# A change to a kernel

A Trainium2 kernel in raw Bass. Each change is traced through the code before it is run; then its result is given, and at the end why.

## The inputs

From the reference program:

~~~python
D_MODEL = 1024
BATCH = 1
SEQ = 256
DEPTH = 2
GRID_W = 64
HEAD_DIM = 64
A_Q_HEADS = 8
A_KV_HEADS = 2
A_GROUP = A_Q_HEADS // A_KV_HEADS
B_HEADS = 4
B_V_DIM = 2 * HEAD_DIM
A_WIDTH = A_Q_HEADS * HEAD_DIM
B_WIDTH = B_HEADS * B_V_DIM
A_Q_COLS = A_Q_HEADS * HEAD_DIM
A_KV_COLS = A_KV_HEADS * HEAD_DIM
B_QK_COLS = 2 * B_HEADS * HEAD_DIM
B_V_COLS = B_HEADS * B_V_DIM
IN_COLS = A_Q_COLS + 2 * A_KV_COLS + 2 * B_QK_COLS + B_V_COLS
N_BRANCH = 2
D_FF = 2816
Q_BLOCK = 128
ROPE_THETA = 10000.0
ROPE_AXIS_DIM = HEAD_DIM // 2
N_ADA = 9
EPS = 1e-6
CTX_LEN = 256
MIX_HALF = D_MODEL // 2
RET_HEADS = 4
RET_DV = MIX_HALF // RET_HEADS
RET_DK = RET_DV // 2
RET_DECAY_BASE = 5
GLA_HEADS = 4
GLA_DV = MIX_HALF // GLA_HEADS
GLA_DK = GLA_DV // 2
GLA_GATE_RANK = 16
GLA_GATE_TAU = 16.0
SCAN_CHUNK = 64
RET_QK = RET_HEADS * RET_DK
RET_V = RET_HEADS * RET_DV
GLA_QK = GLA_HEADS * GLA_DK
GLA_V = GLA_HEADS * GLA_DV
ATT_HEAD_DIM = 64
ATT_Q_HEADS = D_MODEL // ATT_HEAD_DIM
def setup_inputs(seed=0):
    out = dict(first_inputs(seed))
    for name, value in second_inputs(seed + 1).items():
        if name != "x":
            out[name + "_2"] = value
    return out
def setup_inputs(seed=0):
    import zlib
    import numpy as np
    out = dict(_drawn_inputs(seed))
    spreads = {}
    factors = {'ada_b': 4.479,
     'norm_g': 7.278,
     'qk_g': 8.0,
     'lam_p': 8.0,
     'subln_g': 8.0,
     'b_gate': 24.742,
     'final_g': 2.777,
     'ev_gla_gk_b_2': 8.0,
     'ev_gla_norm_g_2': 91.068,
     'od_sink_2': 34.157,
     'ev_ret_theta_2': 6.468}
    for name, (base, spread) in spreads.items():
        noise = np.random.default_rng([zlib.crc32(name.encode()), seed]).standard_normal(out[name].shape)
        drawn = base * np.exp(spread * noise) if base else spread * noise
        out[name] = __import__('jax').numpy.asarray(drawn.astype(out[name].dtype))
    for name, factor in factors.items():
        out[name] = (out[name] * factor).astype(out[name].dtype)
    return out
~~~

## The kernel

This version passes the check below. Parts that the changes do not touch are left out, as marked.

~~~python
from contextlib import ExitStack
import numpy as np
import concourse.bass as bass
from concourse import mybir
F32 = mybir.dt.float32
F32R = mybir.dt.float32r
ALU = mybir.AluOpType
ACT = mybir.ActivationFunctionType
AX_X = mybir.AxisListType.X
P = 128
T = 256
D = 1024
KB = D // P
CH = 2048
RING = 3
# ... lines 16 to 18 left out
BODIES = 5
# ... lines 20 to 22 left out
def shape_constants():
    i = np.arange(P)
    t = np.arange(T)
    ident = np.eye(P)
    ones = np.ones((P, P))
# ... lines 28 to 42 left out
    cols = np.zeros((P, 8))
# ... lines 44 to 51 left out
    row, col = t // 64, t % 64
# ... lines 53 to 69 left out
        self.sem, self.name, self.book, self.count = sem, name, book, 0
    def next(self, key):
        self.count += 1
        self.book[self.name, key] = self.count
        return 1
# ... lines 75 to 78 left out
    def at(self, key):
        if self.book["known"]:
            return self.book[self.name, key]
        return 1
def program(nc, A, out_ap, book):
    ctx = ExitStack()
    with ctx:
        def sb(name, shape, dt=F32):
            return ctx.enter_context(nc.sbuf_tensor(name, shape, dt))
        def sem(name):
            return ctx.enter_context(nc.semaphore(name))
# ... lines 90 to 98 left out
        hid = sb("hid", [P, 3, 2, T])
        resx = sb("resx", [P, KB, T])
        resc = sb("resc", [P, KB, T])
        nraw = sb("nraw", [P, KB, T])
# ... lines 103 to 105 left out
        pcol = sb("pcol", [P, 512])
        cact = sb("cact", [P, 3, KB])
        mcol = sb("mcol", [P, 38 * KB])
        ecol = sb("ecol", [P, 160])
        arena = sb("arena", [P, 47 * 256])
        R = ctx.enter_context(nc.psum_tensor("R", [P, 4, 512], F32))
        Y = ctx.enter_context(nc.psum_tensor("Y", [P, 4, 512], F32))
# ... lines 113 to 115 left out
        ident, ones = K("ident"), K("ones")
# ... lines 117 to 119 left out
        def part(at, blocks, width=T):
# ... lines 121 to 167 left out
        def ec(name, k=0, n=None):
            a, w = ecol_at[name]
            return ecol[:, a + k:a + k + (w - k if n is None else n)]
        stat = ecol[:, 80:160]
        def ada(l, v):
            return (A["ada_w"], l, v, 0, row_at["ada_b"] + 72 * l + 8 * v, ("ada", l, v))
# ... lines 174 to 199 stand in the diff
                  ("odc", 2), ("odx", 6), ("odo", 4), ("M1", 32)]
# ... lines 201 to 209 left out
        ff0 = {name: i for i, name in enumerate(("F0", "F1", "F2", "F3", "Mc", "M0", "M1"))}
        chunk_landed = [sem(f"chunk_landed{i}") for i in range(RING)]
# ... lines 212 to 217 stand in the diff
        table_landed = signal("table_landed")
        x_landed = sem("x_landed")
        lrw_landed = signal("lrw_landed")
        out_landed = sem("out_landed")
        pe_out = signal("pe_out")
        act_out = signal("act_out")
        dve_out = signal("dve_out")
# ... lines 225 to 228 left out
        START = 1
# ... lines 230 to 255 left out
        def _(sp):
# ... lines 257 to 268 left out
            def load(n, src, i=0, shape=(8, 256)):
                if n >= RING or not isinstance(i, int):
                    sp.wait_ge(lo_done, START + n - RING + 1 + 6 * i)
                dst = stage[:, n % RING, :].rearrange("p (a b) -> p a b", a=shape[0])
                sp.dma_start(dst, src).then_inc(chunk_landed[n % RING], 16)
            def cols(w, j, width=256):
# ... lines 275 to 329 left out
            table_load(1, (dve_out.sem, dve_out.at("table_free")))
# ... lines 331 to 344 left out
            sp.wait_ge(act_out.sem, act_out.at("out"))
            sp.dma_start(out_ap.rearrange("b (a p) d -> p (b a) d", p=P),
                         nraw[:].rearrange("p b t -> p (b t)").rearrange("p (a d) -> p a d", a=2)).then_inc(out_landed, 16)
            sp.wait_ge(out_landed, 16)
        @block.gpsimd
        def _(pool):
            def mod_load(m, w, l, v, i=0):
                for q in range(4):
                    c = 4 * m + q
                    if c >= 2:
# ... lines 355 to 372 stand in the diff
            fences = [0]
            def fence(last):
# ... lines 375 to 377 left out
            def product(out, w, k, m, rhs, s, first_mm, last_mm, hidden=None):
                hi = whi[:, s, w:w + P]
                lo = wlo[:, s, w:w + P]
# ... lines 381 to 384 left out
            def up_chunk(n, bank, i=0):
                pe.wait_ge(lo_done, START + n + 1 + 6 * i)
                for f in range(2):
                    for k in range(8):
                        last = product(bank[:, f * T:f * T + T], k * 256 + f * P, k, f,
                                       (xhi[:, k, :], xlo[:, k, :]), n % RING, k == 0, k == 7)
                last.then_inc(chunk_used, 1)
            def down_chunk(n, slot, i, opens):
                pe.wait_ge(lo_done, START + n + 1 + 6 * i)
                for d in range(8):
                    for f in range(2):
                        last = product(Y[:, d // 2, (d % 2) * T:(d % 2) * T + T], f * 1024 + d * P, f, d,
                                       (hhi[:, slot, f, :], hlo[:, slot, f, :]), n % RING,
                                       opens and f == 0 and d % 2 == 0, False)
# ... lines 399 to 421 stand in the diff
                    mm(Y[:, b, :], K("cols")[:, 3:4].to_broadcast([P, P]), base[:, 0:512], start=True, stop=False,
                       skip_group_check=True)
# ... lines 424 to 452 stand in the diff
                    for k in range(4 * h, 4 * h + 4):
                        last = mm(R[:, bank, 0:T], matrix, src[:, k, :], start=k == 0, stop=k == 7)
                last.then_inc(pe_out.sem, pe_out.next((key, "sum")))
            def mean_sums(key, src):
                pe.wait_ge(dve_out.sem, dve_out.at((key, "r")))
# ... lines 458 to 460 left out
            def rms_stat(key):
                column_sums(key, nraw)
# ... lines 463 to 465 left out
            def transpose(out, src, n=P):
                return nc.tensor.transpose(out, src, ident[0:n, 0:n])
            nparam = 16 * (len(rows) + 4)
            pe.wait_ge(param_landed, nparam)
            pe.wait_ge(dve_out.sem, dve_out.at("rows_clear"))
# ... lines 471 to 474 left out
            for s, (src, res) in enumerate(((arena[:, 2048:4096], resx), (nraw[:].rearrange("p b t -> p (b t)"), resc))):
# ... lines 476 to 480 left out
                last.then_inc(pe_out.sem, pe_out.next(("turned", s)))
                pe.wait_ge(act_out.sem, act_out.at(("turned", s)))
            small = arena[0:1, 1024:1024 + 536]
# ... lines 484 to 490 stand in the diff
                pe.wait_ge(x_split.sem, x_split.at(("in", l)))
                for c in range(9):
# ... lines 493 to 498 stand in the diff
                       start=True, stop=True).then_inc(pe_out.sem, pe_out.next(("hsum", l, g)))
                pe.wait_ge(drained.sem, drained.at(("in", l, 8)))
# ... lines 501 to 507 left out
                for g, (a, w) in enumerate(((0, 2), (2, 2), (4, 1))):
                    pe.wait_ge(dve_out.sem, dve_out.at(("normed", l, g)))
                    mm(Y[:, g, 0:w * T], K("rot"), proj[:, a:a + w, :].rearrange("p b t -> p (b t)"),
                       start=True, stop=True).then_inc(pe_out.sem, pe_out.next(("rot", l, g)))
                pe.wait_ge(dve_out.sem, dve_out.at(("roped", l, 2)))
# ... lines 513 to 518 left out
                turned = nraw[:].rearrange("p b t -> p (b t)")
# ... lines 520 to 522 left out
                def scores(s):
                    hp, qt = s // 2, s % 2
                    if s >= 2:
                        pe.wait_ge(act_out.sem, act_out.at(("exp", l, s - 2)))
# ... lines 527 to 583 left out
                for c in range(4):
# ... lines 585 to 587 left out
                    if c == 2:
                        pe.wait_ge(x_split.sem, x_split.at(("branch_b", l)))
                        pe.wait_ge(dve_out.sem, dve_out.at(("mixed", l, 0)))
                    if c == 3:
                        pe.wait_ge(dve_out.sem, dve_out.at(("mixed", l, 1)))
                    pe.wait_ge(lo_done, START + n + c + 1)
                    for f in range(4):
                        bank = R[:, 2 * (c % 2) + f // 2, (f % 2) * T:(f % 2) * T + T]
# ... lines 596 to 598 left out
                    last.then_inc(chunk_used, 1)
# ... lines 600 to 602 left out
            def even(which):
                e = EVEN
                proj, vtok = e["proj"], e["vtok"]
                E = EVEN
# ... lines 607 to 609 left out
                for d in range(2):
                    for k in range(8):
                        last = mm(R[0:16, 3, d * T:(d + 1) * T], e["lrw"][:, k, 16 * d:16 * d + 16], nraw[:, k, :],
                                  start=k == 0, stop=k == 7, skip_group_check=True)
                last.then_inc(pe_out.sem, pe_out.next(("lr", which)))
                for c in range(12):
# ... lines 616 to 621 stand in the diff
                            for t in range(2):
                                mm(Y[:, d, t * T:(t + 1) * T], E["lr"][:, d, t * P:(t + 1) * P], e["gkw"][:, d, :],
                                   start=t == 0, stop=False, skip_group_check=True)
                                last = mm(Y[:, d, t * T:(t + 1) * T], ones[0:1, :], e["gkb"][:, d, :],
                                          start=False, stop=True, skip_group_check=True)
                        last.then_inc(pe_out.sem, pe_out.next(("z", which)))
                pe.wait_ge(drained.sem, drained.at(("ev", which, 11)))
                pe.wait_ge(act_out.sem, act_out.at(("la", which)))
                for g in range(4):
                    kind, hh = g // 2, g % 2
                    for t in range(2):
# ... lines 633 to 636 left out
                pe.wait_ge(act_out.sem, act_out.at(("vt", which)))
                def head_out(u):
                    return Y[:, 2 + (u // 2) % 2, :]
                def decays(u):
                    kind, blk, d = u // 4, (u // 2) % 2, u % 2
                    if kind == 1:
                        pe.wait_ge(dve_out.sem, dve_out.at(("la", which)))
                        if u >= 5:
                            pe.wait_ge(act_out.sem, act_out.at(("ee", which, u - 1)))
# ... lines 646 to 649 left out
                def intra(u):
                    b = u % 2
                    pe.wait_ge(dve_out.sem, dve_out.at(("dec", which, u)))
# ... lines 653 to 725 left out
            def odd():
                O = ODD
# ... lines 728 to 743 left out
                for g in range(5):
                    bank = R[:, g % 2, :] if g != 4 else R[:, 0, :]
# ... lines 746 to 795 left out
                values(15)
                n = first["odo"]
# ... lines 798 to 831 stand in the diff
            mlp("M1")
            ln_stat("lx3", resx)
            pe.wait_ge(dve_out.sem, dve_out.at("final"))
# ... lines 835 to 839 left out
        def _(act):
            links = [0]
            def link(ins):
                links[0] += 1
                ins.then_inc(act_chain, 1)
                act.wait_ge(act_chain, links[0])
            f = nc.scalar.activation
            def done(ins, key):
                ins.then_inc(act_out.sem, act_out.next(key))
            def conv(n, i=0):
# ... lines 850 to 853 left out
                if n >= RING:
                    act.wait_ge(chunk_used, n - RING + 1 + 6 * i)
                nc.scalar.copy(whi[:, s, :], stage[:, s, :]).then_inc(hi_done, 1)
            def gate_act(name, func, j, bank, slot, used, i=0, per=2):
                pr = pair0[name]
                act.wait_ge(chunk_used, used + 1 + 6 * i)
                back = 2 if name[0] == "F" else 3
                if pr + j - back + 1 > 0 or not isinstance(i, int):
                    act.wait_ge(hidden_ready, START + pr + j - back + 1 + per * i)
                f(hid[:, slot, :, :].rearrange("p f t -> p (f t)"), bank, func).then_inc(act_done, 1)
            def hidden_hi(name, j, slot, i=0, per=2):
                pr = pair0[name]
                act.wait_ge(gated_done, START + pr + j + 1 + per * i)
                last = first[name] + (4 + 3 * (j - 2) if name[0] == "F" else 2 + 2 * (j - 3)) + 1
                if j >= 1 and last > 0:
                    act.wait_ge(chunk_used, last + 6 * i)
                nc.scalar.copy(hhi[:, slot, :, :], hid[:, slot, :, :]).then_inc(hidhi_done, 1)
            def ffn(name):
# ... lines 872 to 885 stand in the diff
            def mlp(name):
                n = first[name]
                conv(n + 2)
                gate_act(name, ACT.Relu, 0, R[:, 0, :], 0, n, 0, 3)
                hidden_hi(name, 0, 0, 0, 3)
                def body(b):
# ... lines 892 to 898 stand in the diff
                    with act.Fori(0, BODIES - 1) as b:
                        body(b)
                    body(BODIES - 1)
                else:
                    with act.Fori(0, BODIES) as b:
                        body(b)
# ... lines 905 to 911 stand in the diff
                return f(out, out, ACT.Exp, scale=-0.5)
            def split_hi(key, blocks=KB, at=0, src=None):
                src = nraw if src is None else src
                for h in range(blocks // 4):
                    act.wait_ge(dve_out.sem, dve_out.at((key, "n", h)))
                    done(nc.scalar.copy(xhi[:, at + 4 * h:at + 4 * h + 4, :], src[:, 4 * h:4 * h + 4, :]), (key, "xhi", h))
            def rms(key):
                squares(key, resx, lambda h: (key, "res", h))
                act.wait_ge(pe_out.sem, pe_out.at((key, "sum")))
# ... lines 921 to 923 left out
            def ln(key):
                squares(key, nraw, lambda h: (key, "centered", h))
                act.wait_ge(pe_out.sem, pe_out.at((key, "sum")))
                done(inv_root(rstd, R[:, 0, 0:T], D, eps5), (key, "rstd"))
            act.wait_ge(dve_out.sem, dve_out.at("pcol"))
            done(f(cact[:].rearrange("p a k -> p (a k)"), pcol[:, 0:24], ACT.Silu), "cact")
            for s, res in enumerate((resx, resc)):
                act.wait_ge(pe_out.sem, pe_out.at(("turned", s)))
                done(nc.scalar.copy(res[:].rearrange("p b t -> p (b t)").rearrange("p (b t) -> p b t", b=4), Y[:]), ("turned", s))
            act.wait_ge(dve_out.sem, dve_out.at("lamdot"))
            done(f(stat[0:1, 0:4], stat[0:1, 0:4], ACT.Exp), "lamexp")
            act.wait_ge(dve_out.sem, dve_out.at("small"))
# ... lines 936 to 939 left out
            def mixer(l):
# ... lines 941 to 962 left out
                turned = nraw[:].rearrange("p b t -> p (b t)")
                pt_a = turned[:, 0:1024].rearrange("p (h k q) -> p (h k) q", h=2, k=2)
                pt_d = turned[:, 1024:1536].rearrange("p (k q) -> p k q", k=2)
                def exps(s):
# ... lines 967 to 969 left out
                    for h in range(2):
                        f(pa[:, h, :], R[:, 2 + s % 2, h * T:(h + 1) * T], ACT.Exp, scale=SCALE,
                          bias=stat[:, o + 4 + h:o + 5 + h], accum_out=stat[:, o + 8 + h:o + 9 + h])
                    for h in range(2):
                        last = f(pd[:, h, :], pd[:, h, :], ACT.Exp, scale=SCALE,
                                 bias=stat[:, o + 6 + h:o + 7 + h], accum_out=stat[:, o + 10 + h:o + 11 + h])
# ... lines 976 to 992 left out
                for s in range(8):
# ... lines 994 to 998 left out
                    for h in range(2):
                        last = f(gates[:, 2 * s + h, :], R[:, 0, h * T:(h + 1) * T], ACT.Sigmoid,
                                 bias=pc("b_gate", 16 * l + 2 * s + h))
# ... lines 1002 to 1021 left out
            def even(which):
                E = EVEN
# ... lines 1024 to 1078 left out
            def odd():
                O = ODD
                split_hi("odc")
                n = first["odc"]
                for c in range(2):
                    conv(n + c + 2)
                    act.wait_ge(chunk_used, n + c + 1)
                    dst = O["k" if c == 0 else "v"][:, :, T:2 * T]
# ... lines 1087 to 1090 left out
                for c in range(6):
                    conv(n + c + 2)
                    act.wait_ge(chunk_used, n + c + 1)
                    dst = O["q"][:, 2 * c:2 * c + 2, :] if c < 4 else O["k" if c == 4 else "v"][:, :, 0:T]
# ... lines 1095 to 1100 left out
                def exps(h):
                    o = 20 * (h % 2)
                    act.wait_ge(dve_out.sem, dve_out.at(("odmax", h)))
                    for qt in range(2):
                        f(O["p"][h % 2][:, qt, :], R[:, qt, :], ACT.Exp, scale=SCALE,
                          bias=stat[:, o + 2 + qt:o + 3 + qt], accum_out=stat[:, o + 6 + qt:o + 7 + qt])
# ... lines 1107 to 1164 left out
        def _(dve):
            v = nc.vector
            links = [0]
            def link(ins):
                links[0] += 1
                ins.then_inc(dve_chain, 1)
                dve.wait_ge(dve_chain, links[0])
            def done(ins, key):
                ins.then_inc(dve_out.sem, dve_out.next(key))
            def own(key):
                dve.wait_ge(dve_out.sem, dve_out.at(key))
            def conv(n, i=0):
                if isinstance(i, int) and n + 6 * i >= NCH:
                    return
# ... lines 1179 to 1213 stand in the diff
                dve.wait_ge(hidhi_done, pair0[name] + j + 1 + per * i)
                v.tensor_tensor(hlo[:, slot, :, :], hid[:, slot, :, :], hhi[:, slot, :, :].bitcast(F32), ALU.subtract) \
# ... lines 1216 to 1255 stand in the diff
                    body(BODIES - 1)
# ... lines 1257 to 1272 stand in the diff
                                                  scalar=gain(k), in1=res[:, k, :], op0=ALU.mult, op1=ALU.add)
                    if k % 4 == 3:
                        done(last, (key, "res", k // 4))
            def wide(ap, blocks=KB):
                return ap.unsqueeze(1).to_broadcast([P, blocks, T])
            def affine(key, src, scale, shift, dst=None):
                dst = nraw if dst is None else dst
# ... lines 1280 to 1283 left out
            def split_lo(key, src=None, at=0, blocks=KB, split_key=None):
                src = nraw if src is None else src
                for h in range(blocks // 4):
                    dve.wait_ge(act_out.sem, act_out.at((key, "xhi", h)))
# ... lines 1288 to 1293 stand in the diff
                                                in1=pc("norm_g", 24 * l + 8 * i, 8), op0=ALU.add, op1=ALU.mult))
                dve.wait_ge(act_out.sem, act_out.at((key, "rstd")))
                if key == "n6":
                    for k in range(KB):
# ... lines 1298 to 1304 left out
            def ln(key, res, layer, i):
# ... lines 1306 to 1317 left out
                dve.wait_ge(act_out.sem, act_out.at((key, "rstd")))
# ... lines 1319 to 1327 left out
            for i, count in enumerate((lo_done, gated_done, hidden_ready, act_done)):
                v.memset(stat[:, 72 + i:73 + i], 0.0).then_inc(count, START)
# ... lines 1330 to 1333 left out
            done(v.tensor_copy(pcol[:], R[:, 0, :]), "pcol")
# ... lines 1335 to 1342 left out
            dve.wait_ge(act_out.sem, act_out.at("lamexp"))
# ... lines 1344 to 1351 left out
            v.tensor_copy(ec("neglam"), R[:, 2, 0:2])
            dve.wait_ge(act_out.sem, act_out.at("lg"))
# ... lines 1354 to 1379 stand in the diff
                    dve.wait_ge(act_out.sem, act_out.at(("hrstd", l, g)))
                    gain = pcol[:, row_at["qk_g", l, a // 4]:row_at["qk_g", l, a // 4] + 1]
                    done(v.scalar_tensor_tensor(out=words(proj[:, a:a + w, :]), in0=words(proj[:, a:a + w, :]), scalar=gain,
                                                in1=words(part(23 + a, w)), op0=ALU.mult, op1=ALU.mult), ("normed", l, g))
# ... lines 1384 to 1402 left out
                def normalise(s):
                    pa, pd = prob(s)
                    o = 20 * (s % 2)
                    dve.wait_ge(act_out.sem, act_out.at(("exp", l, s)))
# ... lines 1407 to 1430 left out
                for c in range(4):
                    conv(n + c + 2)
                    dve.wait_ge(chunk_used, n + c + 1)
                    for b in range(2):
                        k = 4 * (c % 2) + 2 * b
                        bank = R[:, 2 * (c % 2) + b, :].rearrange("p (f t) -> p f t", f=2)
# ... lines 1437 to 1448 left out
                dve.wait_ge(chunk_used, n + 8)
# ... lines 1450 to 1459 left out
            def even(which, res):
                E = EVEN
                proj = E["proj"]
                ci = 1 if which == "x" else 2
                modulated(("ev", which), res, ci, 0, 0)
# ... lines 1465 to 1470 stand in the diff
                        done(v.scalar_tensor_tensor(out=la, in0=Y[:, 0:2, :], scalar=0.0, in1=la, op0=ALU.min, op1=ALU.subtract),
                             ("la", which))
                dve.wait_ge(act_out.sem, act_out.at(("vt", which)))
# ... lines 1474 to 1480 left out
                def decays(u):
                    kind, blk, d, b = u // 4, (u // 2) % 2, u % 2, u % 2
                    q, k = proj[:, 12 * kind + blk, :], proj[:, 12 * kind + 2 + blk, :]
                    dve.wait_ge(act_out.sem, act_out.at(("ee", which, u)))
# ... lines 1485 to 1499 left out
                def scan(u):
# ... lines 1501 to 1508 left out
                    for i, c in enumerate(order):
# ... lines 1510 to 1512 left out
                        dst = sp[:, order[i + 1], :] if i < 3 else E["fin"][:, u, :]
# ... lines 1514 to 1541 left out
                v.tensor_scalar(res[:], res[:], ALPHA, None, ALU.mult).then_inc(dve_chain, 1)
# ... lines 1543 to 1546 left out
                dve.wait_ge(chunk_used, n + 4)
                residual("l" + which + "0", res, lambda k: mc(("mod", 0, 2, ci), k))
# ... lines 1549 to 1555 stand in the diff
                O = ODD
                modulated("odc", resc, 2, 1, 0)
# ... lines 1558 to 1560 left out
                dve.wait_ge(chunk_used, n + 2)
# ... lines 1562 to 1670 left out
~~~

## The check

Each version is built for the chip and then run in the instruction-level simulator with its race detector on. The run must end, and the outputs must be finite and agree with the reference within bounds. A version can fail by a data race, a semaphore race, a deadlock, NaN or inf, wrong values, a read of memory that it has not written, or a refusal by the build. The simulator fills memory that was never written with NaN and refuses most reads of bytes that still belong to an earlier tile. The race detector takes semaphore waits and drains, with what follows from them, as order. Queue order serves between TensorE's matmuls and transposes, except in the row-tile case below; on another engine it does not order a compute instruction's write after an earlier compute instruction's read, whatever the distance. It also counts as data races, when nothing orders them, two engines on one PSUM bank and 32-partition quadrant, reads included; two matmuls from different row tiles of one tiling mode into one bank and quadrant; and two Pool instructions in which different Q7 cores both read or both write the same 16 partitions, the cores being counted from each operand's start partition. A wait on an engine's compute instruction covers its earlier compute instructions. Most reads of SBUF or PSUM bytes last written under another tensor's name are refused, padding included.

## Change 1, to the kernel above

~~~diff
--- before.py
+++ after.py
@@ -174,26 +174,29 @@
         def wmod(l, v, which):
             return (A["w_mod_2"], l, v, which, row_at["b_mod"] + 48 * l + 8 * v, ("mod", l, v, which))
         MODS = {
-            "start": ([ada(0, 0), ada(0, 1)], [], []),
-            "F0": ([ada(0, 2)], [ada(0, v) for v in range(3, 8)], [ada(0, 8)]),
-            "F1": ([ada(1, 0)], [ada(1, v) for v in range(1, 6)], [ada(1, 6)]),
-            "F2": ([ada(1, 7)], [wmod(0, v, 1) for v in range(5)], [ada(1, 8)]),
-            "F3": ([wmod(0, 5, 1)], [wmod(0, v, 2) for v in range(5)], [wmod(0, 5, 2)]),
-            "Mc": ([wmod(1, 5, 1)], [wmod(1, v, 1) for v in range(5)], [wmod(1, 0, 2)]),
-            "M0": ([wmod(1, 1, 2)], [], []),
-            "M1": ([], [], []),
+            "start": ([ada(0, 0), ada(0, 1)], []),
+            "F0": ([ada(0, 2)], [ada(0, v) for v in range(3, 8)]),
+            "in0": ([ada(0, 8), ada(1, 0)], []),
+            "F1": ([ada(1, 1)], [ada(1, v) for v in range(2, 7)]),
+            "F2": ([ada(1, 7)], [wmod(0, v, 1) for v in range(5)]),
+            "in1": ([ada(1, 8), wmod(0, 5, 1)], []),
+            "F3": ([wmod(1, 5, 1)], [wmod(0, v, 2) for v in range(5)]),
+            "evx": ([wmod(1, 0, 2), wmod(1, 1, 2)], []),
+            "Mc": ([wmod(0, 5, 2)], [wmod(1, v, 1) for v in range(5)]),
         }
         mod_first, mod_col, m = {}, {}, 0
         for phase in MODS:
             mod_first[phase] = m
-            for v in MODS[phase][0] + MODS[phase][1] + MODS[phase][2]:
+            for v in MODS[phase][0] + MODS[phase][1]:
                 mod_col[v[5]] = m
                 m += 1
         NMOD = m
         def mc(key, k=0, n=1):
             a = mod_col[key] * KB + k
             return mcol[:, a:a + n]
-        macc = arena[:, 0:7 * 1024].rearrange("p (v n) -> p v n", v=7)
+        macc_arena = arena[:, 43 * 256:47 * 256]
+        macc_even = hid[:].rearrange("p s f t -> p (s f t)")[:, 0:1024]
+        macc_of = lambda phase: macc_even if phase == "evx" else macc_arena
         PHASES = [("F0", 33), ("in0", 9), ("gate0", 8), ("out0", 8), ("F1", 33),
                   ("F2", 33), ("in1", 9), ("gate1", 8), ("out1", 8), ("F3", 33),
                   ("evc", 12), ("evoc", 4), ("evx", 12), ("evox", 4), ("Mc", 32), ("M0", 32),
@@ -212,6 +215,8 @@
         hi_done, lo_done, chunk_used = sem("hi_done"), sem("lo_done"), sem("chunk_used")
         mod_landed = [sem("mod_landed0"), sem("mod_landed1")]
         mod_step = sem("mod_step")
+        mod_turned = sem("mod_turned")
+        mod_taken = sem("mod_taken")
         act_done, gated_done = sem("act_done"), sem("gated_done")
         hidhi_done, hidden_ready = sem("hidhi_done"), sem("hidden_ready")
         param_landed = sem("param_landed")
@@ -355,18 +360,14 @@
                         pool.wait_ge(mod_step, 2 * (c - 1) + 8 * i)
                     src = w[l].rearrange("(k p) n -> p k n", p=P)[:, 2 * q:2 * q + 2, bass.ds(v * 1024, 1024)]
                     pool.dma_start(modw[:, c % 2, :].rearrange("p (a b) -> p a b", a=2), src).then_inc(mod_landed[c % 2], 16)
-            for phase, (pro, loop, epi) in MODS.items():
+            for phase, (single, loop) in MODS.items():
                 m = mod_first[phase]
-                for w, l, v, _, _, _ in pro:
+                for w, l, v, _, _, _ in single:
                     mod_load(m, w, l, v)
                     m += 1
                 if loop:
                     with pool.Fori(0, len(loop)) as i:
                         mod_load(m, loop[0][0], loop[0][1], i + loop[0][2], i)
-                    m += len(loop)
-                for w, l, v, _, _, _ in epi:
-                    mod_load(m, w, l, v)
-                    m += 1
         @block.tensor
         def _(pe):
             mm = nc.tensor.matmul
@@ -399,23 +400,28 @@
                 last.then_inc(chunk_used, 1)
             def ffn(name):
                 n, pr = first[name], pair0[name]
+                def up_gate(j, n, i=0):
+                    pe.wait_ge(act_done, START + pr + j + 2 * i)
+                    up_chunk(n, R[:, 0, :], i)
                 def up(j, n, i=0):
-                    s = j % 2
-                    if pr + j >= 2 or not isinstance(i, int):
-                        pe.wait_ge(act_done, START + pr + j - 1 + 2 * i)
-                        pe.wait_ge(gated_done, START + pr + j - 1 + 2 * i)
-                    up_chunk(n, R[:, 2 * s, :], i)
-                    up_chunk(n + 1, R[:, 2 * s + 1, :], i)
+                    pe.wait_ge(gated_done, START + pr + j + 2 * i)
+                    up_chunk(n, R[:, 1, :], i)
                 def down(j, n, i=0):
                     pe.wait_ge(hidden_ready, START + pr + j + 1 + 2 * i)
                     down_chunk(n, j % 2, i, False)
                 pe.wait_ge(x_split.sem, x_split.at(name))
-                up(0, n)
+                up_gate(0, n)
+                up(0, n + 1)
                 zero_y()
+                m = mod_first[name] + len(MODS[name][0]) - 1
                 with pe.Fori(0, BODIES) as b:
                     for j in range(2):
-                        up(1 + j, n + 2 + 3 * j, b)
+                        up_gate(1 + j, n + 2 + 3 * j, b)
+                        if j == 0:
+                            turn_mod(name, m, b)
+                        up(1 + j, n + 3 + 3 * j, b)
                         down(j, n + 4 + 3 * j, b)
+                turn_mod(name, m + BODIES)
                 down(10, n + 32)
             def zero_y():
                 for b in range(4):
@@ -424,29 +430,32 @@
             def mlp(name):
                 n, pr = first[name], pair0[name]
                 def up(j, n, i=0):
-                    pe.wait_ge(act_done, START + pr + j - 2 + 3 * i)
-                    up_chunk(n, R[:, j % 3, :], i)
+                    pe.wait_ge(act_done, START + pr + j + 3 * i)
+                    up_chunk(n, R[:, 0, :], i)
                 def down(j, n, i=0):
                     pe.wait_ge(hidden_ready, START + pr + j + 1 + 3 * i)
                     down_chunk(n, j % 3, i, False)
                 pe.wait_ge(x_split.sem, x_split.at(name))
                 up(0, n)
                 zero_y()
+                m = mod_first[name] + len(MODS[name][0]) - 1 if name in MODS else None
                 with pe.Fori(0, BODIES) as b:
                     for j in range(3):
                         up(1 + j, n + 1 + 2 * j, b)
+                        if j == 0 and m is not None:
+                            turn_mod(name, m, b)
                         down(j, n + 2 + 2 * j, b)
+                if m is not None:
+                    turn_mod(name, m + BODIES)
                 down(15, n + 31)
-            def turn_mods(phase):
-                total = sum(len(x) for x in MODS[phase])
-                if not total:
-                    return
-                pe.wait_ge(mod_step, 8 * (mod_first[phase] + total))
-                for v in range(total):
-                    for k in range(KB):
-                        last = mm(R[:, 3, v * KB + k:v * KB + k + 1], macc[:, v, k * P:(k + 1) * P], ones[:, 0:1],
-                                  start=True, stop=True)
-                last.then_inc(pe_out.sem, pe_out.next(("mods", phase)))
+            def turn_mod(phase, m, i=0, banks=None):
+                banks = R[:, 2:4, :] if banks is None else banks
+                pe.wait_ge(mod_step, 8 * (m + 1) + 8 * i)
+                if m > 0:
+                    pe.wait_ge(mod_taken, m + i)
+                for k in range(KB):
+                    last = nc.tensor.transpose(banks[:, k // 4, (k % 4) * P:(k % 4 + 1) * P], macc_of(phase)[:, k * P:(k + 1) * P], ident)
+                last.then_inc(mod_turned, 1)
             def column_sums(key, src, matrix=ones, bank=0):
                 for h in range(2):
                     pe.wait_ge(act_out.sem, act_out.at((key, "sq", h)))
@@ -484,7 +493,6 @@
             mm(R[:, 1, 0:24], ones[0:1, :], small[:, 0:24], start=True, stop=True).then_inc(pe_out.sem, pe_out.next("small"))
             pe.wait_ge(dve_out.sem, dve_out.at("lam"))
             mm(R[:, 2, 0:2], ones[0:1, :], stat[0:1, 4:6], start=True, stop=True).then_inc(pe_out.sem, pe_out.next("lam"))
-            turn_mods("start")
             def mixer(l):
                 n = first[f"in{l}"]
                 proj = part(0, 18)
@@ -493,6 +501,8 @@
                     if c >= 3:
                         pe.wait_ge(drained.sem, drained.at(("in", l, c - 3)))
                     up_chunk(n + c, R[:, c % 3, :])
+                    if c in (4, 8):
+                        turn_mod(f"in{l}", mod_first[f"in{l}"] + c // 8, banks=Y[:, 2:4, :])
                 for g, (a, w) in enumerate(((0, 2), (2, 2), (4, 1))):
                     pe.wait_ge(act_out.sem, act_out.at(("hsq", l, g)))
                     mm(Y[:, g, 0:w * T], K("blk"), part(18, 5)[:, a:a + w, :].rearrange("p b t -> p (b t)"),
@@ -616,6 +626,8 @@
                     if c >= 3:
                         pe.wait_ge(drained.sem, drained.at(("ev", which, c - 3)))
                     up_chunk(n + c, R[:, c % 3, :])
+                    if which == "x" and c in (5, 10):
+                        turn_mod("evx", mod_first["evx"] + c // 10, banks=Y[:, 2:4, :])
                     if c == 1:
                         pe.wait_ge(act_out.sem, act_out.at(("lr", which)))
                         for d in range(2):
@@ -798,34 +810,28 @@
                 pe.wait_ge(x_split.sem, x_split.at("odo"))
                 for c in range(4):
                     up_chunk(n + c, Y[:, c, :])
-            def ff_done(name):
-                turn_mods(name)
-            rms_stat("n0")
+            column_sums("n0", nraw)
+            for m in range(2):
+                turn_mod("start", m)
             ffn("F0")
-            ff_done("F0")
             rms_stat("n1")
             mixer(0)
             rms_stat("n2")
             ffn("F1")
-            ff_done("F1")
             rms_stat("n3")
             ffn("F2")
-            ff_done("F2")
             rms_stat("n4")
             mixer(1)
             rms_stat("n5")
             ffn("F3")
-            ff_done("F3")
             rms_stat("n6")
             even("c")
             ln_stat("lc0", resc)
             even("x")
             ln_stat("lx0", resx)
             mlp("Mc")
-            ff_done("Mc")
             ln_stat("lc1", resc)
             mlp("M0")
-            ff_done("M0")
             ln_stat("lx1", resx)
             odd()
             ln_stat("lx2", resx)
@@ -872,14 +878,14 @@
                 n = first[name]
                 conv(n + 2)
                 conv(n + 3)
-                gate_act(name, ACT.Silu, 0, R[:, 0, :], 0, n + 1)
+                gate_act(name, ACT.Silu, 0, R[:, 0, :], 0, n)
                 hidden_hi(name, 0, 0)
                 with act.Fori(0, BODIES) as b:
                     for j in range(2):
                         s = (1 + j) % 2
                         conv(n + 4 + 3 * j, b)
                         conv(n + 5 + 3 * j, b)
-                        gate_act(name, ACT.Silu, 1 + j, R[:, 2 * s, :], s, n + 3 + 3 * j, b)
+                        gate_act(name, ACT.Silu, 1 + j, R[:, 0, :], s, n + 2 + 3 * j, b)
                         conv(n + 6 + 3 * j, b)
                         hidden_hi(name, 1 + j, s, b)
                 conv(n + 34)
@@ -892,7 +898,7 @@
                     for j in range(3):
                         s = (1 + j) % 3
                         conv(n + 3 + 2 * j, b)
-                        gate_act(name, ACT.Relu, 1 + j, R[:, s, :], s, n + 1 + 2 * j, b, 3)
+                        gate_act(name, ACT.Relu, 1 + j, R[:, 0, :], s, n + 1 + 2 * j, b, 3)
                         conv(n + 4 + 2 * j, b)
                         hidden_hi(name, 1 + j, s, b, 3)
                 if name == "M1":
@@ -905,7 +911,10 @@
                 conv(n + 33)
             def squares(key, src, ready):
                 for h in range(2):
-                    act.wait_ge(dve_out.sem, dve_out.at(ready(h)))
+                    if key == "n0":
+                        act.wait_ge(act_out.sem, act_out.at(("turned", 1)))
+                    else:
+                        act.wait_ge(dve_out.sem, dve_out.at(ready(h)))
                     done(f(nraw[:, 4 * h:4 * h + 4, :], src[:, 4 * h:4 * h + 4, :], ACT.Square), (key, "sq", h))
             def inv_root(out, src, n, eps):
                 link(f(out, src, ACT.Ln, scale=1.0 / n, bias=eps))
@@ -1179,35 +1188,49 @@
                 s = n % RING
                 dve.wait_ge(hi_done, n + 1 + 6 * i)
                 v.tensor_tensor(wlo[:, s, :], stage[:, s, :], whi[:, s, :].bitcast(F32), ALU.subtract).then_inc(lo_done, 1)
-            def mod_step_op(m, slot, which, t, i=0):
+            def mod_step_op(phase, m, which, t, i=0):
                 c = 4 * m + t // 2
                 if t % 2 == 0:
                     dve.wait_ge(mod_landed[c % 2], 16 * (c // 2 + 1) + 32 * i)
                 w = modw[:, c % 2, (t % 2) * 1024:(t % 2) * 1024 + 1024]
                 cc = cact[:, which, t:t + 1]
-                if isinstance(i, int):
-                    acc = macc[:, slot, :]
-                else:
-                    acc = macc[:, bass.ds(i + slot, 1), :].rearrange("p a n -> p (a n)")
+                acc = macc_of(phase)
                 if t == 0:
+                    if m > 0:
+                        dve.wait_ge(mod_turned, m + i)
                     v.tensor_scalar(acc, w, cc, None, ALU.mult).then_inc(mod_step, 1)
                 else:
                     dve.wait_ge(mod_step, 8 * m + t + 8 * i)
                     v.scalar_tensor_tensor(out=acc, in0=w, scalar=cc, in1=acc, op0=ALU.mult, op1=ALU.add).then_inc(mod_step, 1)
-            def mod_ops(phase, where, b, lo, hi):
-                pro, loop, epi = MODS[phase]
-                m = mod_first[phase]
-                if where == "pro" and pro:
+            def mod_single(phase, q, lo, hi):
+                for t in range(lo, hi):
+                    mod_step_op(phase, mod_first[phase] + q, MODS[phase][0][q][3], t)
+            def mod_loop(name, b, lo, hi):
+                if name in MODS:
                     for t in range(lo, hi):
-                        mod_step_op(m, 0, pro[0][3], t)
-                if where == "loop" and loop:
-                    for t in range(lo, hi):
-                        mod_step_op(m + len(pro), 1, loop[0][3], t, b)
-                if where == "epi" and epi:
-                    for t in range(lo, hi):
-                        mod_step_op(m + len(pro) + len(loop), 1 + len(loop), epi[0][3], t)
-            def gated(name, j, bank, slot, i=0, per=2):
+                        mod_step_op(name, mod_first[name] + len(MODS[name][0]), MODS[name][1][0][3], t, b)
+            def take_mod(m, i=0, banks=None):
+                banks = R[:, 2:4, :] if banks is None else banks
+                dve.wait_ge(mod_turned, m + 1 + i)
+                dst = mcol[:, 8 * m:8 * m + 8] if isinstance(i, int) else mcol[:, bass.ds(8 * i + 8 * m, 8)]
+                v.tensor_reduce(dst, banks.rearrange("p a (k n) -> p (a k) n", k=4), AX_X, ALU.add).then_inc(mod_taken, 1)
+            def mod_bias(phase):
+                vectors = MODS[phase][0] + MODS[phase][1]
+                dve.wait_ge(mod_taken, mod_first[phase] + len(vectors))
+                a = 0
+                while a < len(vectors):
+                    b = a + 1
+                    while b < len(vectors) and vectors[b][4] == vectors[b - 1][4] + 8:
+                        b += 1
+                    m, row = mod_first[phase] + a, vectors[a][4]
+                    cols = mcol[:, 8 * m:8 * (m + b - a)]
+                    last = v.tensor_tensor(cols, cols, pcol[:, row:row + 8 * (b - a)], ALU.add)
+                    a = b
+                link(last)
+            def gated(name, j, bank, slot, i=0, per=2, used=0):
                 dve.wait_ge(act_done, START + pair0[name] + j + 1 + per * i)
+                if bank is not None:
+                    dve.wait_ge(chunk_used, used + 1 + 6 * i)
                 h = hid[:, slot, :, :].rearrange("p f t -> p (f t)")
                 v.tensor_tensor(h, h, h if bank is None else bank, ALU.mult).then_inc(gated_done, 1)
             def hidden_lo(name, j, slot, i=0, per=2):
@@ -1216,40 +1239,51 @@
                     .then_inc(hidden_ready, 1)
             def ffn(name):
                 n = first[name]
+                m = mod_first[name]
                 conv(n + 2)
-                mod_ops(name, "pro", 0, 0, 4)
+                mod_single(name, 0, 0, 4)
                 conv(n + 3)
-                gated(name, 0, R[:, 1, :], 0)
-                mod_ops(name, "pro", 0, 4, 8)
+                gated(name, 0, R[:, 1, :], 0, used=n + 1)
                 hidden_lo(name, 0, 0)
+                mod_single(name, 0, 4, 8)
                 with dve.Fori(0, BODIES) as b:
                     for j in range(2):
                         s = (1 + j) % 2
                         conv(n + 4 + 3 * j, b)
-                        mod_ops(name, "loop", b, 4 * j, 4 * j + 2)
+                        if j == 1:
+                            mod_loop(name, b, 2, 4)
                         conv(n + 5 + 3 * j, b)
-                        gated(name, 1 + j, R[:, 2 * s + 1, :], s, b)
+                        gated(name, 1 + j, R[:, 1, :], s, b, used=n + 3 + 3 * j)
+                        if j == 0:
+                            take_mod(m, b)
                         conv(n + 6 + 3 * j, b)
                         hidden_lo(name, 1 + j, s, b)
-                        mod_ops(name, "loop", b, 4 * j + 2, 4 * j + 4)
+                        if j == 0:
+                            mod_loop(name, b, 0, 2)
+                        else:
+                            mod_loop(name, b, 4, 8)
+                take_mod(m + BODIES)
+                mod_bias(name)
                 conv(n + 34)
-                mod_ops(name, "epi", 0, 0, 8)
             def mlp(name):
                 n = first[name]
                 conv(n + 2)
                 gated(name, 0, None, 0, 0, 3)
-                mod_ops(name, "pro", 0, 0, 8)
                 hidden_lo(name, 0, 0, 0, 3)
+                if name in MODS:
+                    mod_single(name, 0, 0, 8)
                 def body(b):
                     for j in range(3):
                         s = (1 + j) % 3
-                        lo = (0, 3, 6, 8)
                         conv(n + 3 + 2 * j, b)
                         gated(name, 1 + j, None, s, b, 3)
-                        mod_ops(name, "loop", b, lo[j], lo[j] + 1)
+                        if name in MODS and j == 0:
+                            take_mod(mod_first[name], b)
+                        if j > 0:
+                            mod_loop(name, b, 3 * j - 1, 3 * j)
                         conv(n + 4 + 2 * j, b)
                         hidden_lo(name, 1 + j, s, b, 3)
-                        mod_ops(name, "loop", b, lo[j] + 1, lo[j + 1])
+                        mod_loop(name, b, 3 * j, 3 * j + 2)
                 if name == "M1":
                     with dve.Fori(0, BODIES - 1) as b:
                         body(b)
@@ -1257,16 +1291,10 @@
                 else:
                     with dve.Fori(0, BODIES) as b:
                         body(b)
+                if name in MODS:
+                    take_mod(mod_first[name] + BODIES)
+                    mod_bias(name)
                 conv(n + 33)
-                mod_ops(name, "epi", 0, 0, 8)
-            def take_mods(phase):
-                pro, loop, epi = MODS[phase]
-                if not pro + loop + epi:
-                    return
-                dve.wait_ge(pe_out.sem, pe_out.at(("mods", phase)))
-                for i, (_, _, _, _, bias, key) in enumerate(pro + loop + epi):
-                    last = v.tensor_tensor(mc(key, 0, 8), R[:, 3, i * KB:(i + 1) * KB], pcol[:, bias:bias + 8], ALU.add)
-                link(last)
             def residual(key, res, gain, banks=Y):
                 for k in range(KB):
                     last = v.scalar_tensor_tensor(out=res[:, k, :], in0=banks[:, k // 2, (k % 2) * T:(k % 2) * T + T],
@@ -1288,6 +1316,11 @@
                     last = v.tensor_tensor(xlo[:, at + 4 * h:at + 4 * h + 4, :], src[:, 4 * h:4 * h + 4, :],
                                            xhi[:, at + 4 * h:at + 4 * h + 4, :].bitcast(F32), ALU.subtract)
                 last.then_inc(x_split.sem, x_split.next(split_key if split_key is not None else key))
+            def refine(y, t, sums, n, eps):
+                link(v.tensor_tensor(t, y, y, ALU.mult))
+                link(v.tensor_tensor(t, t, sums, ALU.mult))
+                link(v.tensor_scalar(t, t, -0.5 / n, 1.5, ALU.mult, ALU.add))
+                link(v.tensor_tensor(y, y, t, ALU.mult))
             def rms(key, target, l, i):
                 if key != "n6":
                     link(v.scalar_tensor_tensor(out=ec("scale"), in0=mc(("ada", l, 3 * i + 1), 0, 8), scalar=1.0,
@@ -1354,26 +1387,28 @@
             lg = ec("lg_all").rearrange("p (a h) -> p a h", h=2)
             v.tensor_copy(ec("lg")[0:64, :], lg[0:64, :, 0])
             link(v.tensor_copy(ec("lg")[64:128, :], lg[64:128, :, 1]))
-            dve.wait_ge(act_out.sem, act_out.at("cact"))
-            dve.wait_ge(act_out.sem, act_out.at(("turned", 1)))
-            for m in range(2):
-                for t in range(8):
-                    mod_step_op(m, m, 0, t)
-            take_mods("start")
-            for h in range(2):
-                done(v.memset(stat[:, 70 + h:71 + h], 0.0), ("n0", "res", h))
             conv(0)
             conv(1)
+            dve.wait_ge(act_out.sem, act_out.at("cact"))
+            for m in range(2):
+                mod_single("start", m, 0, 8)
+                take_mod(m)
+            mod_bias("start")
             def ada_residual(name, key, l, i):
-                take_mods(name)
                 link(v.tensor_scalar(ec("g2x"), mc(("ada", l, 3 * i + 2), 0, 8), 0.5, None, ALU.mult))
                 dve.wait_ge(chunk_used, first[name] + 33)
                 residual(key, resx, lambda k: ec("g2x", k, 1))
             def mixer(l):
                 n = first[f"in{l}"]
                 proj = part(0, 18)
+                m = mod_first[f"in{l}"]
                 for c in range(9):
                     conv(n + c + 2)
+                    if c < 8:
+                        mod_single(f"in{l}", c // 4, 2 * (c % 4), 2 * (c % 4) + 2)
+                    if c in (4, 8):
+                        take_mod(m + c // 8, banks=Y[:, 2:4, :])
+                mod_bias(f"in{l}")
                 dve.wait_ge(table_landed.sem, table_landed.at(0))
                 cos, sin = cos_sin[:, 0, :], cos_sin[:, 1, :]
                 for g, (a, w) in enumerate(((0, 2), (2, 2), (4, 1))):
@@ -1465,6 +1500,14 @@
                 n = first["ev" + which]
                 for c in range(12):
                     conv(n + c + 2)
+                    if which == "x":
+                        if c < 10:
+                            lo, hi = (0, 2, 4, 6, 7, 8)[c % 5], (0, 2, 4, 6, 7, 8)[c % 5 + 1]
+                            mod_single("evx", c // 5, lo, hi)
+                        if c in (5, 10):
+                            take_mod(mod_first["evx"] + c // 10, banks=Y[:, 2:4, :])
+                        if c == 10:
+                            mod_bias("evx")
                     if c == 3:
                         dve.wait_ge(act_out.sem, act_out.at(("la", which)))
                         la = E["la"].rearrange("p d t f -> p d (t f)")
@@ -1549,7 +1592,6 @@
             def alpha(res):
                 link(v.tensor_scalar(res[:], res[:], ALPHA, None, ALU.mult))
             def mlp_residual(name, key, res, layer, ci):
-                take_mods(name)
                 dve.wait_ge(chunk_used, first[name] + 32)
                 residual(key, res, lambda k: mc(("mod", layer, 5, ci), k))
             def odd():
~~~

### Trace

1. Hunks in order.
- MODS: per-phase `single` and `loop` lists; `macc` becomes 1024 columns at arena blocks 43–46, or in `hid` for "evx".
- New semaphores `mod_turned` and `mod_taken`; the pool loads follow the new lists.
- PE: the ffn gate uses R bank 0 and up uses bank 1; mlp up uses bank 0 only. `turn_mod` transposes into R banks 2–3, or into Y banks 2–3 inside `mixer` and `even("x")`.
- `turn_mods` and `ff_done` are removed; "n0" uses `column_sums` and "start" uses two `turn_mod`s.
- ACT: new banks and chunk counts; the "n0" squares wait on ACT's `turned`.
- DVE: `mod_single`, `mod_loop`, `take_mod`, `mod_bias`; `gated` waits on `chunk_used`; `refine` is added and no printed line calls it; `take_mods` is removed.

2. Vector count: start 2, F0 6 (8), in0 2 (10), F1 6 (16), F2 6 (22), in1 2 (24), F3 6 (30), evx 2 (32), Mc 6 (38). `mcol` has 38 * KB columns, so the last index fits. `macc_even` takes 1024 of hid's 1536. The pool recomputes `m = mod_first[phase]` per phase, so dropping `m += len(loop)` is harmless. Load c waits for `mod_step` 2(c-1), the end of chunk c-2 in the same `modw` half.

3. Does each transposed column hold the right sum? `macc[:, k*P:(k+1)*P]` goes to bank k // 4, column (k % 4) * 128. `take_mod` reduces the last 128 of `"p a (k n) -> p (a k) n"`, giving 8 columns, each a sum over source partitions. Four fp32 transposes share a bank with disjoint columns and nothing accumulates, which the Trainium skill calls fine even with every one clearing the bits. The DVE has one PSUM input and writes SBUF, which is legal. `mod_bias` joins consecutive rows; `mcol` columns run in the same order, so merging wmod(0,5,·) with wmod(1,0,·) is also right.

4. ffn, b = 0, with n the first chunk. PE: gate n to R0, up n+1 to R1. Then gate n+2 waits for `act_done >= START+pr+1`, so gate 0 has been read. `turn_mod(m)` waits for `mod_step` 8(m+1), met by `mod_single` 0–8 ahead of the DVE loop. Up n+3 waits for `gated_done >= START+pr+1`. ACT gate 1 waits for `chunk_used` n+3, and `gated` 1 for n+4; both match chunks n+2 and n+3.
For b = 2 every chunk count rises by 12 and every pair count by 4. For b = 4, j = 1 the DVE has converted n+33, so `down(10, n + 32)` has its weights before `conv(n + 34)`. The final `turn_mod(m+5)` needs `mod_step` 8(m+6), the end of the fifth loop vector. No cycle here.

5. Accumulator reuse in the ffn: step t = 0 of loop trip b waits for `mod_turned >= first+1+b`, and `take_mod(m, b)` precedes it on the DVE with the same wait. The next turn waits for `mod_taken` m+i, so R2–R3 are not overwritten while the reduction reads them. Mlp splits its eight steps 0–1, 2, 3–4, 5, 6–7; the turn at the next j = 0 finds all eight. M0 and M1 are absent from MODS and every mod call there is guarded.

6. Start: `turn_mod("start", 0)` overwrites R2, which the DVE read for `neglam`. Its wait on `mod_step` 8 covers that earlier DVE copy. The wait on `("turned", 1)` goes away on the DVE, but the accumulator moved from arena 0–7167 to 11008–12031, off the printed x staging at 2048–4095. ACT's "n0" squares overwrite `nraw` only after ACT's own wait on `("turned", 1)`, which follows the PE's reads. What else the arena holds at 43–46 is in left-out lines.

7. Mixer, DVE order: c = 0..3 do vector 0; c = 4 starts vector 1 after `mod_turned >= first+1`, then takes vector 0; c = 7 ends vector 1. PE turns vector 0 after chunk n+4 and vector 1 after n+8. Chunk n+8 needs `conv(n+8)`, done at DVE c = 6. This cannot deadlock.

8. Who protects Y banks 2–3 after the second mixer turn? At c = 8 the PE issues eight transposes into `Y[:, 2:4, :]` and increments `mod_turned`. The DVE then reads both banks: `take_mod(m + c // 8, banks=Y[:, 2:4, :])`, and increments `mod_taken`. The PE's next work is the head sums: g = 0 to Y0, g = 1 to Y1, and g = 2, with (a, w) = (4, 1), to `Y[:, 2, 0:256]`, which is one of the two banks being reduced.

9. Is that write held until the reduction is over? Its only printed wait is `act_out.at(("hsq", l, g))`. No `mod_taken` wait stands between; the next one is in the following phase's `turn_mod`. The wait on `drained ("in", l, 8)` comes after the sums, and the DVE's mixer loop drains nothing, so the drains and squares fall to ACT.
Could ACT's `hsq` carry the order? ACT's mixer lines are left out. What the DVE signals after this `take_mod` is `mod_taken`, a chain link, then `normed`, which itself needs `hrstd`, hence a head sum. No hunk adds a `mod_taken` wait to ACT. `lo_done` from `conv(n+10)` comes before `take_mod` and does not cover it. So on the printed lines nothing orders the DVE read of Y bank 2 before the PE's g = 2 write: a write after read on the same bytes, and a PE/DVE access to the same bank and quadrants. It arises in mixer 0 and again in mixer 1.

10. The like place in `even("x")`: turns at c = 5 and 10 into Y2–Y3. `z` uses Y0–Y1, and `intra` waits for a DVE `dec` event queued after the second `take_mod`; where lines 633–636 write is left out. `macc_even` is read by the PE at c = 10, before Mc's gate writes `hid`.

11. Weighing: counts, indices, values and progress hold on the printed lines. The mixer's second turn leaves a reader in Y2 that the next head sum does not wait for; only an unseen ACT wait could save it. The forecast is a data race, first met in mixer 0 between `take_mod` and the g = 2 head-sum matmul.

Verdict before the run: it fails with a data race (chance of passing: 14 in 100).

### Result

The version failed with a data race.

~~~text
PsumBankConflict: PSUM bank conflict (core 0): PE WRITE(Y) and the earlier DVE READ(Y) both use PSUM bank 6, partitions 0-31, and nothing orders them: the earlier instruction is DVE instruction #210 and engine PE is only synchronized with DVE instructions through #208.
Prior Instruction I-12990 : DVE TensorReduce wait:S[mod_turned]>=10 out=[dt.float32@mcol_set+72:[[304, 128], [1, 8]]] in=[dt.float32@Y_set+1024:[[2048, 128], [128, 8], [1, 128]]] op=AluOpType.add axis=AxisListType.X  update:S[mod_taken]++1
Current Instruction I-2153 :  PE Matmult wait:S[act_out]>=18 out=[dt.float32@Y_set+1024:[[2048, 128], [1, 256]]] in=[dt.float32@arena_set+5632:[[12032, 128], [1, 256]], dt.float32@base_set+256:[[1672, 128], [1, 128]]] start_tensor_calc=True stop_tensor_calc=True tile_size=(128, 128) tile_position=(0, 0)  update:S[pe_out]++1
~~~

## Trying a fix

Steps 8 and 9 found it: I-12990 is vector 9's `take_mod` (`mod_turned` 10, `mcol` 72), and I-2153 the g = 2 head sum in Y bank 2. The PE needs `mod_taken` 10 first. Lines 633-636 possibly expose step 10's second turn likewise, so it gets a wait too.

~~~diff
--- before.py
+++ after.py
@@ -504,4 +504,5 @@
                     if c in (4, 8):
                         turn_mod(f"in{l}", mod_first[f"in{l}"] + c // 8, banks=Y[:, 2:4, :])
+                pe.wait_ge(mod_taken, mod_first[f"in{l}"] + 2)
                 for g, (a, w) in enumerate(((0, 2), (2, 2), (4, 1))):
                     pe.wait_ge(act_out.sem, act_out.at(("hsq", l, g)))
@@ -639,4 +640,6 @@
                         last.then_inc(pe_out.sem, pe_out.next(("z", which)))
                 pe.wait_ge(drained.sem, drained.at(("ev", which, 11)))
+                if which == "x":
+                    pe.wait_ge(mod_taken, mod_first["evx"] + 2)
                 pe.wait_ge(act_out.sem, act_out.at(("la", which)))
                 for g in range(4):
~~~

Each wait puts both reductions of its phase before the PE's next work in Y: counts 10 and 24 in the mixers, 32 in `even("x")`. Each `take_mod` needs only a turn already issued and conversions whose chunks the PE has already consumed, so no cycle arises. The remaining risk is a fault that the first hid, in left-out readers of arena blocks 43 to 46 or later phases; the printed orders there look sound. Chance of passing: 82 in 100.

The patched version passed the check.

The pass confirms that the `mod_taken` waits close the race and cause no deadlock; the patched version was not run on a chip. It cures the fault and keeps the whole change. The mixer wait also holds the g = 0 and g = 1 sums, which write Y banks 0 and 1, so their possible overlap with the reduction is given up. The "evx" wait rests on a guess at left-out lines 633–636, and no run tested it alone. The try's words on conversions were wrong: the last conversions ahead of the second reduction, `conv(n + 9)` and `conv(n + 10)` in the mixer and `conv(n + 12)` in `even("x")`, are of chunks that the PE has not yet consumed. What must be consumed is the chunk that held the same ring slot, n+6 or n+7 in the mixer and n+9 in `even("x")`, and the PE has used it before it reaches the new wait, so this makes no cycle.

## Why change 1 failed

The deciding rule is the check's and that of the Trainium skill's page "PSUM — Partial Sum Buffer": two engines on one bank and quadrant need an order. On a chip, by that page, an overlap raises `PSUM_COLLISION` and spoils reads, and an early write would replace sums still unread. Whether the two overlap in time on a chip was not run.

In the earlier kernel the head-sum lines stand too, but the modulation sums lay in `R[:, 3, ...]` and no `take_mod` read Y.

The trace in hindsight. The forecast was right. Steps 8 and 9 decided it, and they hold. Step 9 left the ACT lines open, since they are left out; the message settles that they give no order for this reduction. That the race comes again in mixer 1 was not run, the check having stopped in mixer 0. Step 10 left open where lines 633–636 write in `even("x")`; the patched version adds a wait there, but no run shows whether a race stood without it.

To carry over. When scratch results move into a PSUM bank that a later matmul reuses, check that the matmul is ordered after the read of the scratch, by a wait on a count that the reader raises on that read or on a later compute instruction, or on a later signal that depends on the read. A wait on the producer of the matmul's own operand serves only if that producer is itself ordered after the read or is a later compute instruction of the reader's engine.
